# A change to a kernel

A Trainium2 kernel in raw Bass. Each change is traced through the code before it is run; then its result is given, and at the end why.

## The inputs

From the reference program:

~~~python
D_MODEL = 1024
BATCH = 1
SEQ = 512
DEPTH = 1
GRID_W = 64
CTX_LEN = 256
N_HEADS = 16
Q_RANK = 256
KV_RANK = 128
NOPE_DIM = 64
ROPE_DIM = 32
V_DIM = 64
ROPE_THETA = 10000.0
Q_BLOCK = 128
ATTN_SCALE = (NOPE_DIM + ROPE_DIM) ** -0.5
CONV_CH = D_MODEL
CONV_WIDTH = 31
CONV_HALF = CONV_WIDTH // 2
P_HEADS = 8
N_KEYS = 128
N_EXPERTS = N_KEYS * N_KEYS
P_DK = 256
P_TOPK = 16
P_CHUNK = 128
EPS = 1e-6
OFF_Q = 0
OFF_KV = Q_RANK
OFF_CONV = Q_RANK + KV_RANK + ROPE_DIM
OFF_GATE = OFF_CONV + 2 * CONV_CH
N_IN = OFF_GATE + 2 * D_MODEL
DEPTH_2 = 2
N_MIXERS = 2
N_A = (DEPTH_2 + 1) // 2
N_B = DEPTH_2 // 2
A_HEADS = 16
A_QK_DIM = 64
A_V_DIM = 64
A_KV_RANK = 256
IDX_HEADS = 8
IDX_DIM = 64
TOPK_MAX = 256
A_SPLITS = [A_HEADS * A_QK_DIM,
            A_HEADS * A_QK_DIM + A_KV_RANK,
            A_HEADS * A_QK_DIM + A_KV_RANK + IDX_HEADS * IDX_DIM,
            A_HEADS * A_QK_DIM + A_KV_RANK + IDX_HEADS * IDX_DIM + IDX_DIM]
A_IN = A_SPLITS[-1] + IDX_HEADS
def setup_inputs(seed=0):
    out = dict(first_inputs(seed))
    for name, value in second_inputs(seed + 1).items():
        if name != "x":
            out[name + "_2"] = value
    return out
def setup_inputs(seed=0):
    import zlib
    import numpy as np
    out = dict(_drawn_inputs(seed))
    spreads = {}
    factors = {'ctx': 3.555,
     'norm1_g': 5.769,
     'q_norm_g': 8.0,
     'kv_norm_g': 8.0,
     'conv_b': 6.969,
     'conv_ln_g': 5.741,
     'conv_ln_b': 8.0,
     'ada_b_2': 3.517,
     'a_kv_norm_2': 8.0,
     'b_subln_2': 8.0}
    for name, (base, spread) in spreads.items():
        noise = np.random.default_rng([zlib.crc32(name.encode()), seed]).standard_normal(out[name].shape)
        drawn = base * np.exp(spread * noise) if base else spread * noise
        out[name] = __import__('jax').numpy.asarray(drawn.astype(out[name].dtype))
    for name, factor in factors.items():
        out[name] = (out[name] * factor).astype(out[name].dtype)
    return out
~~~

## The kernel

This version passes the check below. Parts that the changes do not touch are left out, as marked.

~~~python
from contextlib import ExitStack
import numpy as np
import concourse.bass as bass
from concourse import mybir
F32 = mybir.dt.float32
F32R = mybir.dt.float32r
U32 = mybir.dt.uint32
ACT = mybir.ActivationFunctionType
ALU = mybir.AluOpType
AX = mybir.AxisListType
P = 128
D = 1024
KC = D // P
T = 512
TC = 256
TB = T // P
KEYS = T + TC
HEADS = 16
PAIRS = HEADS // 2
NOPE, ROPE, VD = 64, 32, 64
QK = NOPE + ROPE
# ... lines 22 to 25 left out
IDX_H = 8
# ... lines 27 to 32 left out
SCALE1 = float(QK) ** -0.5
SCALE2 = 64.0 ** -0.5
IW_SCALE = float(IDX_H) ** -0.5 * 64.0 ** -0.5
ALPHA = 4.0 ** 0.25
LAM_INIT = 0.8 - 0.6 * float(np.exp(-0.3))
BUCKETS = 32
# ... lines 39 to 44 stand in the diff
R_MLA = R_GATE + 4
R_WO = R_MLA + 2
R_PW = R_WO + 2
# ... lines 48 to 63 left out
MOD_UP = 16
MODX_N = 32 + 96
# ... lines 66 to 75 left out
BIAS_Z = 640
def down_round(q):
    if q < 2 * LATE:
# ... lines 79 to 85 stand in the diff
    bias_row_dram = nc.dram_tensor("bias_row_scratch", [HEADS, P, BIAS_Z], F32)
    bias_rows = bias_row_dram.ap()
    with ExitStack() as ctx:
        def sem(name):
            return ctx.enter_context(nc.semaphore(name))
        base = (nc.sbuf_base + 127) // 128 * 128
        def at(kb, name, shape, dt=F32):
            return nc.alloc_sbuf_tensor_at(name, shape, dt, offset=base + int(kb * 1024))
# ... lines 94 to 98 left out
        X = at(56, "X", [P, KC, T])
        RH = at(72, "RH", [P, KC, T], F32R)
        RL = at(88, "RL", [P, KC, T], F32R)
# ... lines 102 to 104 left out
        t_sb = [at(112 + 2 * j, f"t_sb{j}", [P, T]) for j in range(2)]
        f_sb = [at(116 + 2 * j, f"f_sb{j}", [P, T]) for j in range(2)]
        pk = at(120, "pk", [P, PACK])
        ident = at(122.5, "ident", [P, P])
        ones = at(123, "ones", [P, P])
        MOD = at(123.5, "MOD", [P, MOD_UP, 2])
        MODX = at(123.625, "MODX", [P, MODX_N])
# ... lines 112 to 114 left out
        nmax = at(124.4375, "nmax", [P, 2])
        psum_row = at(124.5, "psum_row", [P, 2])
        rrow = at(124.5625, "rrow", [P, 2])
        lam = at(124.625, "lam", [P, 8])
        cvec = at(124.6875, "cvec", [P, 8, 4])
        shift = at(124.8125, "shift", [P, 8])
# ... lines 121 to 127 stand in the diff
        CKL = at(S + 34, "CKL", [P, KEYS], F32R)
        trig_sb = at(S + 37, "trig_sb", [P, T])
        CX = at(S + 39, "CX", [P, KC, TC])
        CH = at(S + 47, "CH", [P, KC, TC], F32R)
        CL = at(S + 55, "CL", [P, KC, TC], F32R)
# ... lines 133 to 141 stand in the diff
        gate_sb = at(S + 33, "gate_sb", [P, KC, T])
        VH = at(S + 49, "VH", [P, KC, T], F32R)
# ... lines 144 to 170 left out
        WH = [at(S + 32 + 8 * j, f"WH{j}", [P, RING, T], F32R) for j in range(2)]
        WL = [at(S + 48 + 8 * j, f"WL{j}", [P, RING, T], F32R) for j in range(2)]
        ge = [at(S + 64 + 2 * j, f"ge{j}", [P, T]) for j in range(RING)]
        wf = [at(S + 72 + 2 * j, f"wf{j}", [P, T]) for j in range(2)]
        KVH = at(S, "KVH", [P, 2, T], F32R)
# ... lines 176 to 205 left out
        ps = ctx.enter_context(nc.psum_tensor("ps", [P, 8, T], F32))
        psf = ps[:].rearrange("p b t -> p (b t)")
        def bank(b, n=T):
            return psf[:, b * T:b * T + n]
# ... lines 210 to 212 left out
        consts_in = sem("consts_in")
        x_in, ctx_in = sem("x_in"), sem("ctx_in")
        landed = [sem(f"landed{j}") for j in range(RING)]
        hi_done, lo_done, unit_done = sem("hi_done"), sem("lo_done"), sem("unit_done")
# ... lines 217 to 226 left out
        x_made = sem("x_made")
        in_evac_a, in_evac_d = sem("in_evac_a"), sem("in_evac_d")
# ... lines 229 to 236 stand in the diff
        tap_done = sem("tap_done")
        wo_evac, pw_evac, out_evac, m_hi = sem("wo_evac"), sem("pw_evac"), sem("out_evac"), sem("m_hi")
# ... lines 239 to 260 left out
        att = [{n: sem(f"{n}_{a}") for n in shared + own}
# ... lines 262 to 275 left out
        def split_hi(act, r, j):
# ... lines 277 to 279 left out
            nc.scalar.activation(w_hi[j][:], raw[j][:], ACT.Copy).then_inc(hi_done, 1)
# ... lines 281 to 286 left out
        def hi_ahead(act, r, j):
            split_hi(act, *ahead(r, j))
        def lo_ahead(dve, r, j):
            split_lo(dve, *ahead(r, j))
        def product(slot, weight_tiles, out_ap, rhs_pairs, start=True, stop=True):
            last = None
            n = len(weight_tiles)
            for x, (k, (rh, rl)) in enumerate(zip(weight_tiles, rhs_pairs)):
                nc.tensor.matmul(out_ap, w_hi[slot][:, k, :], rh, start=start and x == 0, stop=False)
                nc.tensor.matmul(out_ap, w_hi[slot][:, k, :], rl, start=False, stop=False)
                last = nc.tensor.matmul(out_ap, w_lo[slot][:, k, :], rh, start=False,
                                        stop=stop and x == n - 1)
            return last
        def slab(h, l, lo=0, n=8):
# ... lines 301 to 359 left out
        def dve_scaled(dve, tl, src, n, w, hi=None, lo=None):
# ... lines 361 to 366 left out
        def act_affine(act, tl, n, w, func, a, b, hi=None, dst=None, k0=0):
            for k in range(k0, k0 + n):
                g = tl["f"]
                act.wait_ge(norm_t, tl["t"] + 1)
                if hi is not None:
# ... lines 372 to 374 left out
                    nc.scalar.activation(f_sb[g % 2][:, 0:w], t_sb[g % 2][:, 0:w], func, bias=b(k),
                                         scale=a(k)).then_inc(norm_f, 1)
                    tl["lo"] += 1
                else:
                    nc.scalar.activation(dst(k), t_sb[g % 2][:, 0:w], func, bias=b(k),
                                         scale=a(k)).then_inc(norm_f, 1)
# ... lines 381 to 385 left out
        def pe_mean(pe, tl, src, k, made=False, b=5):
# ... lines 387 to 389 left out
            mm = nc.tensor.matmul(bank(b), ones[:], src(k), start=(k == 0), stop=(k == KC - 1))
            if k == KC - 1:
                mm.then_inc(sums_done, 1)
                tl["mean"] += 1
        def dve_centre(dve, tl, src, b=5):
# ... lines 395 to 398 left out
            for k in range(KC):
                nc.vector.tensor_tensor(src(k), src(k), rinv[:], ALU.subtract).then_inc(centred, 1)
# ... lines 401 to 420 left out
        def _(sp):
            def weights(r, j):
                sp.wait_ge(lo_done, RING * r + j + 1 - RING)
                sp.dma_start(raw[j][:].rearrange("p a b -> p (a b)"),
# ... lines 425 to 430 stand in the diff
                if q == 0:
                    sp.dma_start(X[:], x_t).then_inc(x_in, 16)
            sp.dma_start(CX[:], ctx_t).then_inc(ctx_in, 16)
            for j in range(RING):
                sp.dma_start(raw[j][:].rearrange("p a b -> p (a b)"), w_all[j]).then_inc(landed[j], 16)
            sp.dma_start(crow[:], bass.AP(c_rows.tensor, 0, [[0, P], [1, D]])).then_inc(crow_in, 16)
            def modulation(n, slot):
                sp.wait_ge(modx_used, n - 1)
                sp.dma_start(mod_in[slot][:], w_modr[n]).then_inc(mod_landed[slot], 16)
            for x in range(2):
                sp.dma_start(mod_in[x][:], w_modr[x]).then_inc(mod_landed[x], 16)
# ... lines 442 to 481 left out
        def _(pool):
# ... lines 483 to 576 left out
        def act_attention(act, tl, a):
# ... lines 578 to 595 left out
            def exponential(p, n):
                m, b = order(a)[n]
                w = (b + 1) * P
                act.wait_ge(A["mx"], 8 * p + n + 1)
                freed = 8 * p + n - 3 if a == 0 else 4 * p + n // 2 - 1
                if freed > 0:
                    act.wait_ge(A["tp"], freed)
                sc.activation(P2[n % 4][:, 0:w], ss[n % 2][:, 0:w], ACT.Exp,
                              bias=nmax[:, n % 2:n % 2 + 1],
                              accum_out=psum_row[:, n % 2:n % 2 + 1]).then_inc(A["ex"], 1)
            def turned(p, x):
                b = x % 4
                h = x // 4 if a == 0 else p % 2
                act.wait_ge(A["tp"], turns * p + x + 1)
                if b == 0 and p >= (1, 2)[a]:
                    act.wait_ge(A["pv"], 2 * p - 1 + h if a == 0 else p - 1)
                sc.activation(PT2[h][:, 0:b + 1, b * P:(b + 1) * P],
                              bank(4 + x % 2, (b + 1) * P).rearrange("p (c k) -> p c k", k=P),
                              ACT.Copy).then_inc(A["te"], 1)
# ... lines 615 to 638 left out
            for p in range(PAIRS):
                more = p + 1 < PAIRS
# ... lines 641 to 687 left out
        def act_mlp(act, tl, a, r0):
            sc, L = nc.scalar, mlp[a]
            for i in range(2):
                for n in range(16):
# ... lines 692 to 695 left out
                    sc.activation(t_sb[n % 2][:], bank(j), ACT.Relu).then_inc(L["free"], 1)
                    act.wait_ge(L["sq"], 16 * i + n + 1)
                    sc.activation(HH[:, n, :], f_sb[n % 2][:], ACT.Copy).then_inc(L["hh"], 1)
                for n in range(16):
                    hi_ahead(act, r0 + i * 8 + 4 + n // 4, n % 4)
        @block.scalar
# ... lines 702 to 708 stand in the diff
            act_squares(act, tl, xk, KC, T)
            act_root(act, tl, KC, T, 0)
            meet(act, "act", tl)
            act_affine(act, tl, KC, T, ACT.Identity, lambda k: gain[:, k, 0:1],
                       lambda k: MOD[:, k, 0:1], hi=rhk)
            act.wait_ge(ctx_in, 16)
            act_squares(act, tl, lambda k: CX[:, k, :], KC, TC)
# ... lines 716 to 721 left out
            for j in range(RING):
                hi_ahead(act, R_IN, j)
                if j < 2:
                    act.wait_ge(unit_done, j + 1)
                    sc.activation(cqT[:, j, :], bank(j), ACT.Copy).then_inc(in_evac_a, 1)
# ... lines 727 to 747 left out
            for lo, w in ((0, T), (T, TC)):
                act_squares(act, tl, lambda k: ckvT[:, lo:lo + w], 1, w)
                act_root(act, tl, 1, w, 0)
                act_affine(act, tl, 1, w, ACT.Identity, lambda k: col("kv_norm_g"), lambda k: 0.0,
                           hi=lambda k: CKH[:, lo:lo + w])
            for j in range(2):
                act.wait_ge(gate_out[j], 16 * 8)
# ... lines 755 to 800 stand in the diff
            centred_y = act_centred(act, tl)
            def swish(k):
                act_affine(act, tl, 2, T, ACT.Silu, lambda k: col("conv_ln_g", k),
                           lambda k: col("conv_ln_b", k), hi=lambda k: VH[:, k, :], k0=k)
            hi_ahead(act, R_WO, 0)
            act_squares(act, tl, lambda k: yk(k), 4, T, centred_y)
            hi_ahead(act, R_WO, 1)
# ... lines 808 to 820 left out
            act.dma_start(SK[:], sub_keys).then_inc(keys_in, 16)
# ... lines 822 to 824 left out
            for n in range(8):
                hi_ahead(act, R_PW + n // 4, n % 4)
                act.wait_ge(pw_evac, n + 1)
                sc.activation(RH[:, n, :], Mg[:, n, :], ACT.Copy).then_inc(m_hi, 1)
# ... lines 829 to 835 left out
            def scores_out(g):
                act.wait_ge(sc_done, g + 1)
                sc.activation(sc_sb[g][:].rearrange("p b k -> p (b k)"), bank(6 + g % 2),
                              ACT.Copy).then_inc(sc_evac, 1)
            def queries_out(i, r):
                for j in range(RING):
# ... lines 842 to 846 left out
                    sc.activation(qs[g % 2][:], bank(4 + g % 2), ACT.Copy).then_inc(q_ready, 1)
# ... lines 848 to 994 left out
        def dve_mod(dve, slot, times, at_col):
            dve.wait_ge(mod_landed[slot], 16 * times)
            nc.vector.scalar_tensor_tensor(mod_in[slot][:], mod_in[slot][:], 1.0, crow[:], ALU.mult, ALU.mult,
                                           accum_out=at_col).then_inc(modx_used, 1)
# ... lines 999 to 1235 left out
        def dve_mlp(dve, tl, a, r0):
# ... lines 1237 to 1240 left out
            for i in range(2):
                for n in range(16):
# ... lines 1243 to 1249 left out
                    v.tensor_tensor(HL[:, n, :], f_sb[n % 2][:], HH[:, n, :].bitcast(F32),
                                    ALU.subtract).then_inc(L["hl"], 1)
                for n in range(16):
                    lo_ahead(dve, r0 + i * 8 + 4 + n // 4, n % 4)
                    if n % 2:
# ... lines 1255 to 1258 left out
                        else:
                            v.tensor_tensor(Y2[:, d, :], Y2[:, d, :], bank(4 + d % 4), ALU.add).then_inc(L["acc"], 1)
                            dve.drain()
                            v.scalar_tensor_tensor(X[:, d, :], Y2[:, d, :], gain[:, d, 1:2], X[:, d, :],
                                                   ALU.mult, ALU.add).then_inc(x_made, 1)
            dve.drain()
        @block.vector
        def _(dve):
# ... lines 1267 to 1285 left out
            for j in range(RING):
                lo_ahead(dve, R_IN, j)
                if j == 2:
                    dve.wait_ge(unit_done, 3)
                    v.tensor_copy(ckvT[:, 0:T], bank(2))
                    v.tensor_copy(ckvT[:, T:KEYS], bank(5, TC))
                if j == 3:
                    dve.wait_ge(unit_done, 4)
                    v.tensor_tensor(t_sb[0][NOPE:QK], ps[NOPE:QK, 3, :], trig_sb[NOPE:QK], ALU.mult)
# ... lines 1295 to 1302 stand in the diff
                    w = pk[:, bass.ds(c * CONV_W + (_cols["conv_w"] + t), 1)]
                    y = ypad[:, c, t:t + T]
                    acc = f_sb[t % 2]
                    if t == 0:
                        dve.wait_ge(tap_done, 32 * c)
                        ins = v.tensor_scalar(acc[:], y, w, pk[:, bass.ds(c + _cols["conv_b"], 1)],
                                              ALU.mult, ALU.add)
                    elif t == 1:
                        ins = v.tensor_scalar(acc[:], y, w, None, ALU.mult)
                    else:
                        dve.wait_ge(tap_done, 32 * c + t - 1)
                        ins = v.scalar_tensor_tensor(acc[:], y, w, acc[:], ALU.mult, ALU.add)
                    ins.then_inc(tap_done, 1)
            def store_conv(c):
                dve.wait_ge(tap_done, 32 * c + CONV_W)
                v.tensor_tensor(ypad[:, c, 0:T], f_sb[0][:], f_sb[1][:], ALU.add).then_inc(tap_done, 1)
# ... lines 1319 to 1340 left out
            for j in range(RING):
                lo_ahead(dve, R_GATE + 3, j)
            dve_rinv(dve, tl, T)
            dve_scaled(dve, tl, lambda k: cqT[:, k, :], 2, T, lambda k: CQH[:, k, :], lambda k: CQL[:, k, :])
            for lo, w in ((0, T), (T, TC)):
                dve_rinv(dve, tl, w)
# ... lines 1347 to 1395 stand in the diff
            yk = lambda k: ypad[:, k, 0:T]
            vhk = lambda k: VH[:, k, :]
# ... lines 1398 to 1412 left out
            def merged_low(n):
                dve.wait_ge(m_hi, n + 1)
                v.tensor_tensor(RL[:, n, :], Mg[:, n, :], RH[:, n, :].bitcast(F32),
                                ALU.subtract).then_inc(m_lo, 1)
            for n in range(8):
# ... lines 1418 to 1425 left out
                v.tensor_tensor(Mg[:, n, :], Mg[:, n, :], f_sb[0][:], ALU.add).then_inc(pw_evac, 1)
# ... lines 1427 to 1430 left out
            for n in range(8):
                lo_ahead(dve, R_OUT + n // 4, n % 4)
                dve.wait_ge(unit_done, RING * R_OUT + n + 1)
                v.scalar_tensor_tensor(X[:, n, :], bank(n % 4), MODX[:, n:n + 1], X[:, n, :],
                                       ALU.mult, ALU.add).then_inc(out_evac, 1)
# ... lines 1436 to 1716 left out
            def scores(p, n):
                m, b = order(0)[n]
                t = 8 * p + n
                if t == 0:
                    pe.wait_ge(A["q_ev"], PAIRS)
                    pe.wait_ge(A["k_ev"], PAIRS)
                if t == 2:
                    pe.wait_ge(A["vr"], PAIRS)
                if t >= 4:
                    pe.wait_ge(A["mx"], t - 3)
                o, w = 64 * m, (b + 1) * P
                mm(bank(n % 4, w), Qa[o:o + 64, p, b * P:(b + 1) * P], Ka[o:o + 64, p, 0:w],
                   start=True, stop=True).then_inc(A["s"], 1)
            def turn(p, x):
                b, t = x % 4, 8 * p + x
                pe.wait_ge(A["pd"], t + 1)
                if t >= 2:
                    pe.wait_ge(A["te"], t - 1)
                for c in range(b + 1):
                    ins = nc.tensor.transpose(bank(4 + x % 2)[:, c * P:(c + 1) * P],
                                              P2[x % 4][:, c * P:(c + 1) * P], ident[:])
                ins.then_inc(A["tp"], 1)
            def values(p, m):
                pe.wait_ge(A["te"], 8 * p + 4 * m + 4)
                if m == 0 and p >= 2:
                    pe.wait_ge(A["ol"], p - 1)
                rows = slice(64 * m, 64 * m + 64)
                for c in range(TB):
                    ins = mm(ps[rows, 6 + p % 2, c * P:T], Va[p][:, c, rows], PT2[m][:, c, c * P:T],
                             start=(c == 0), stop=(c == TB - 1))
                ins.then_inc(A["pv"], 1)
# ... lines 1748 to 1790 left out
            def scores(p, n):
                m, b = order(1)[n]
                if n == 0:
                    pe.wait_ge(A["q_ev"], p + 1)
                    pe.wait_ge(A["k_ev"], p + 1)
                if 8 * p + n >= 2:
                    pe.wait_ge(A["mx"], 8 * p + n - 1)
                o, w = 64 * m, (b + 1) * P
                mm(bank(n % 2, w), q2[p % 2][o:o + 64, b * P:(b + 1) * P], k2[p % 2][o:o + 64, 0:w],
                   start=True, stop=True).then_inc(A["s"], 1)
            def turn(p, x):
                pe.wait_ge(A["pd"], 4 * p + x + 1)
                if 4 * p + x >= 2:
                    pe.wait_ge(A["te"], 4 * p + x - 1)
                for c in range(x + 1):
                    ins = nc.tensor.transpose(bank(4 + x % 2)[:, c * P:(c + 1) * P],
                                              P2[2 * x % 4][:, c * P:(c + 1) * P], ident[:])
                ins.then_inc(A["tp"], 1)
            def values(p):
                pe.wait_ge(A["te"], 4 * p + 4)
                pe.wait_ge(A["vr"], p + 1)
                if p:
                    pe.wait_ge(A["oh"], p)
                for c in range(TB):
                    ins = mm(ps[:, 6, c * P:T], v2[p % 2][:, c, :], PT2[p % 2][:, c, c * P:T],
                             start=(c == 0), stop=(c == TB - 1))
                ins.then_inc(A["pv"], 1)
# ... lines 1818 to 1881 left out
        def _(pe):
            tl = Tally()
            mm = nc.tensor.matmul
# ... lines 1885 to 1907 left out
            with pe.Fori(0, 4) as i:
# ... lines 1909 to 1911 left out
            pe_sums(pe, tl, 2, T)
            pe_sums(pe, tl, 1, T)
# ... lines 1914 to 1990 stand in the diff
            for n in range(8):
                if n >= 4:
# ... lines 1993 to 2006 left out
            pe.wait_ge(lo_done, RING * R_OUT + 1)
            pe.wait_ge(pw_evac, 5)
            for k in range(8):
                pe.wait_ge(m_lo, k + 1)
                ins = product(0, (k,), bank(0), main[k:k + 1], start=(k == 0), stop=(k == 7))
            ins.then_inc(unit_done, 1)
# ... lines 2013 to 2022 left out
            def scores_of(g):
# ... lines 2024 to 2028 left out
                for b in range(TB):
                    ins = mm(bank(6 + g % 2)[:, b * P:(b + 1) * P], qs[g % 2][:, b * P:(b + 1) * P],
                             SK[:, g, :], start=True, stop=True)
                ins.then_inc(sc_done, 1)
            def queries(i, r):
                for j in range(RING):
                    g = RING * i + j
                    if g >= 2:
                        pe.wait_ge(q_ready, g - 1)
                    if g == 0:
                        pe.wait_ge(root_done, tl["root"])
                        pe_fresh(pe, tl, r, j, 4, main).then_inc(unit_done, 1)
                    else:
                        pe_unit(pe, r, j, 4 + g % 2, main).then_inc(unit_done, 1)
                    if g:
                        scores_of(g - 1)
# ... lines 2045 to 2050 left out
            def down(r, par, q):
                for h in range(2):
                    pe.wait_ge(wl_done, RING * q + 2 * h + 2)
                    pe.wait_ge(lo_done, RING * r + 2 * h + 2)
                    for d in range(8):
# ... lines 2056 to 2060 left out
                        for c in (2 * h, 2 * h + 1):
                            ins = product(c, (d,), bank(4 + d % 4), [(WH[par][:, c, :], WL[par][:, c, :])],
# ... lines 2063 to 2123 left out
            for b in range(TB):
                ins = nc.tensor.transpose(bank(5)[:, b * IDX_H:(b + 1) * IDX_H],
# ... lines 2126 to 2155 left out
def rope_tables():
    rows = T // GRID_W
    r = np.repeat(np.arange(rows), GRID_W)
    c = np.tile(np.arange(GRID_W), rows)
    n = ROPE // 4
    freq = np.float32(10000.0) ** (-np.arange(n, dtype=np.float32) / np.float32(n))
    table = np.zeros((P, T), np.float32)
    for d in range(ROPE):
        ang = (r if d < ROPE // 2 else c).astype(np.float32) * freq[d % n]
        table[NOPE + d] = np.cos(ang)
        table[QK + d] = np.sin(ang) * (-1.0 if d % (2 * n) < n else 1.0)
    return table
# ... lines 2168 to 2176 left out
def kernel(**inputs):
# ... lines 2178 to 2186 left out
    swap = np.arange(ROPE) ^ (ROPE // 4)
    kr = w_in[:, 384:384 + ROPE]
    stream = [tiles(w_in[:, 0:384]), tiles(np.concatenate([zeros(D, NOPE), kr, kr[:, swap]], 1))]
    conv = tiles(w_in[:, 416:416 + 2 * D])
    stream.append(np.stack([conv[0:8], conv[8:16]], 1).reshape(16, P, 8, P))
    stream.append(tiles(w_in[:, 416 + 2 * D:416 + 4 * D]))
# ... lines 2193 to 2199 stand in the diff
    stream += [tiles(a[n][0]) for n in ("w_o_mla", "w_pw", "w_out", "w_pq")]
    up = a["u_experts"][0].reshape(P, P, 8, P).transpose(1, 3, 2, 0)
# ... lines 2202 to 2234 left out
    w_all = np.concatenate(stream, 0).reshape(-1, P, 8 * P)
    assert w_all.shape[0] == RING * (ROUNDS + 1), w_all.shape
    w_mods = tiles(a["w_mod"][0][:, 0:MOD_UP * P]).reshape(MOD_UP, P, 8 * P)
    rest = np.concatenate([a["w_mod"][0][:, MOD_UP * P:], a["ada_w_2"][0], a["ada_w_2"][1]], 1)
    w_modr = rest.T.reshape(MODX_N, P, D)
# ... lines 2240 to 2247 left out
    pack = np.concatenate(parts, 1)
    arrays = {
        "w_all": w_all, "w_mods": w_mods, "w_modr": w_modr,
# ... lines 2251 to 2257 stand in the diff
    }
    arrays = {k: np.ascontiguousarray(v) for k, v in arrays.items()}
# ... lines 2260 to 2262 left out
    build(nc, *aps, out)
# ... lines 2264 to 2266 left out
~~~

## The check

Each version is built for the chip and then run in the instruction-level simulator with its race detector on. The run must end, and the outputs must be finite and agree with the reference within bounds. A version can fail by a data race, a semaphore race, a deadlock, NaN or inf, wrong values, a read of memory that it has not written, or a refusal by the build. The simulator fills memory that was never written with NaN and refuses most reads of bytes that still belong to an earlier tile. The race detector takes semaphore waits and drains, with what follows from them, as order. Queue order serves between TensorE's matmuls and transposes, except in the row-tile case below; on another engine it does not order a compute instruction's write after an earlier compute instruction's read, whatever the distance. It also counts as data races, when nothing orders them, two engines on one PSUM bank and 32-partition quadrant, reads included; two matmuls from different row tiles of one tiling mode into one bank and quadrant; and two Pool instructions in which different Q7 cores both read or both write the same 16 partitions, the cores being counted from each operand's start partition. A wait on an engine's compute instruction covers its earlier compute instructions. Most reads of SBUF or PSUM bytes last written under another tensor's name are refused, padding included.

## Change 1, to the kernel above

~~~diff
--- before.py
+++ after.py
@@ -39,6 +39,7 @@
 GRID_W = 64
 RING = 4
 AHEAD = 3
+BLOCKS = 8 * PAIRS
 R_IN = 0
 R_CONV = 1
 R_GATE = R_CONV + 4
@@ -79,7 +80,7 @@
         return q // 2 if q % 2 == 0 else EARLY + q // 2
     return q - LATE
 SAVED_AT = [q for q in range(CHUNK_ROUNDS) if down_round(q) < EARLY]
-def build(nc, w_all, w_mods, w_modr, c_rows, x_t, ctx_t, pack, trig, sub_keys, rel_bias, bias_hot, b_lambda, out):
+def build(nc, w_all, w_mods, w_modr, c_rows, x_t, ctx_t, pack, trig, trig_q, sub_keys, rel_bias, bias_hot, b_lambda, out):
     gates_dram = nc.dram_tensor("gates_scratch", [16, P, T], F32).ap()
     peer_gate_dram = nc.dram_tensor("peer_gate_scratch", [16, P, P * 32], F32).ap()
     act_dram = nc.dram_tensor("act_scratch", [EARLY, P, RING, T], F32).ap()
@@ -121,7 +122,7 @@
         iota = at(125, "iota", [P, P])
         S = 125.5
         ypad = at(S, "ypad", [P, KC, T + 2 * HALF_W])
-        KT = [at(S + 17 + 3 * m, f"KT{m}", [P, KEYS]) for m in range(2)]
+        KT = [[at(S + kb + 3 * m, f"KT{x}_{m}", [P, KEYS]) for m in range(2)] for x, kb in enumerate((17, 70))]
         CQH = at(S + 23, "CQH", [P, 2, T], F32R)
         CQL = at(S + 27, "CQL", [P, 2, T], F32R)
         CKH = at(S + 31, "CKH", [P, KEYS], F32R)
@@ -133,9 +134,10 @@
         cqT = at(S + 63, "cqT", [P, 2, T])
         ckvT = at(S + 67, "ckvT", [P, KEYS])
         sig = [at(S + 70 + 2 * j, f"sig{j}", [P, T]) for j in range(2)]
-        QT = [at(S + 39 + 2 * m, f"QT{m}", [P, T]) for m in range(2)]
+        QT = [[at(kb + 2 * m, f"QT{x}_{m}", [P, T]) for m in range(2)] for x, kb in enumerate((S + 39, 107))]
         VT = at(S + 43, "VT", [P, KEYS])
-        Vk = at(S + 46, "Vk", [P, 6, P])
+        Vk = [at(kb, f"Vk{x}", [P, 6, P]) for x, kb in enumerate((S + 46, 104))]
+        trig2 = at(S + 80, "trig2", [P, T])
         Pm = [at(S + kb, f"Pm{j}", [P, KEYS]) for j, kb in enumerate((49, 52, 67))]
         PT = at(S + 55, "PT", [P, 6, T])
         Mg = at(S + 17, "Mg", [P, KC, T])
@@ -229,8 +231,7 @@
         sig_done, glu_done = sem("sig_done"), sem("glu_done")
         gate_free = sem("gate_free")
         gate_out = [sem(f"gate_out{j}") for j in range(2)]
-        gen_done, q_evac, k_evac, v_evac, vt_done, v_ready = (
-            sem("gen_done"), sem("q_evac"), sem("k_evac"), sem("v_evac"), sem("vt_done"), sem("v_ready"))
+        gen_mm, gen_out = sem("gen_mm"), sem("gen_out")
         s_done, max_done, exp_done, p_done, tp_done, tp_evac, pv_done, o_hi, o_lo = (
             sem("s_done"), sem("max_done"), sem("exp_done"), sem("p_done"), sem("tp_done"),
             sem("tp_evac"), sem("pv_done"), sem("o_hi"), sem("o_lo"))
@@ -425,6 +426,7 @@
                              w_all[r * RING + j]).then_inc(landed[j], 16)
             sp.dma_start(pk[:], pack).then_inc(consts_in, 16)
             sp.dma_start(trig_sb[:], trig).then_inc(consts_in, 16)
+            sp.dma_start(trig2[:], trig_q).then_inc(consts_in, 16)
             for q in range(4):
                 sp.dma_start(mod_up[q // 2][:, 4 * (q % 2):4 * (q % 2) + 4].rearrange("p m a b -> p m (a b)"),
                              w_mods[4 * q:4 * q + 4].rearrange("m p x -> p m x")).then_inc(up_in[q], 16)
@@ -702,7 +704,7 @@
         def _(act):
             tl = Tally()
             sc = nc.scalar
-            act.wait_ge(consts_in, 32)
+            act.wait_ge(consts_in, 48)
             sc.activation(cvec[:].rearrange("p a b -> p (a b)"), col("c", 0, 32), ACT.Silu).then_inc(cvec_done, 1)
             act.wait_ge(consts_made, 1)
             act.wait_ge(x_in, 16)
@@ -755,46 +757,61 @@
             act.wait_ge(crow_in, 16)
             sc.activation(crow[:], crow[:], ACT.Silu).then_inc(crow_done, 1)
             meet(act, "act", tl)
-            def keys_values(i, pp):
-                p = i * 4 + pp
-                act.wait_ge(gen_done, 4 * p + 1)
-                act.wait_ge(s_done, 8 * p)
-                sc.activation(KT[0][0:NOPE, :], psf[0:NOPE, 0:KEYS], ACT.Copy)
-                sc.activation(KT[1][0:NOPE, :], psf[NOPE:P, 0:KEYS], ACT.Copy).then_inc(k_evac, 1)
-                act.wait_ge(gen_done, 4 * p + 2)
-                act.wait_ge(vt_done, p)
-                sc.activation(VT[:], bank(2, KEYS), ACT.Copy).then_inc(v_evac, 1)
-            with act.Fori(0, 2) as i:
-                for pp in range(4):
-                    p = i * 4 + pp
-                    hi_ahead(act, R_MLA + i, pp)
-                    if pp == 0:
-                        keys_values(i, 0)
-                    act.wait_ge(vt_done, p + 1)
-                    act.wait_ge(pv_done, 2 * p)
-                    sc.activation(Vk[:].rearrange("p c k -> p (c k)"), bank(4, KEYS),
-                                  ACT.Copy).then_inc(v_ready, 1)
-                    def turned(n):
-                        act.wait_ge(tp_done, 8 * p + n + 1)
-                        if n == 0 or n == 4:
-                            act.wait_ge(pv_done, 2 * p + n // 4)
-                        sc.activation(PT[:, :, (n % 4) * P:(n % 4 + 1) * P],
-                                      bank(4, KEYS).rearrange("p (c k) -> p c k", c=6),
-                                      ACT.Copy).then_inc(tp_evac, 1)
-                    for n in range(8):
-                        act.wait_ge(max_done, 8 * p + n + 1)
-                        act.wait_ge(tp_done, 8 * p + max(n - 2, 0))
-                        sc.activation(Pm[n % 3][:], bank(2 * (n % 2), KEYS), ACT.Exp,
-                                      bias=nmax[:, n % 2:n % 2 + 1],
-                                      accum_out=psum_row[:, n % 2:n % 2 + 1]).then_inc(exp_done, 1)
-                        if n >= 2:
-                            turned(n - 2)
-                    turned(6)
-                    turned(7)
-                    if pp < 3:
-                        keys_values(i, pp + 1)
-                    act.wait_ge(pv_done, 2 * p + 2)
-                    sc.activation(RH[:, p, :], bank(6), ACT.Copy).then_inc(o_hi, 1)
+            def piece_out(p, k, b):
+                act.wait_ge(gen_mm, 8 * p + k + 1)
+                x = p % 2
+                if k == 0:
+                    sc.activation(KT[x][0][0:NOPE, 0:T], psf[0:NOPE, b * T:b * T + T], ACT.Copy)
+                    ins = sc.activation(KT[x][1][0:NOPE, 0:T], psf[NOPE:P, b * T:b * T + T], ACT.Copy)
+                elif k == 1:
+                    sc.activation(KT[x][0][0:NOPE, T:KEYS], psf[0:NOPE, b * T:b * T + TC], ACT.Copy)
+                    ins = sc.activation(KT[x][1][0:NOPE, T:KEYS], psf[NOPE:P, b * T:b * T + TC], ACT.Copy)
+                elif k == 3:
+                    sc.activation(QT[x][0][0:NOPE], psf[0:NOPE, b * T:b * T + T], ACT.Copy, scale=SCALE1)
+                    ins = sc.activation(QT[x][1][0:NOPE], psf[NOPE:P, b * T:b * T + T], ACT.Copy, scale=SCALE1)
+                elif k == 4:
+                    ins = sc.activation(VT[:, 0:T], bank(b), ACT.Copy)
+                elif k == 5:
+                    ins = sc.activation(VT[:, T:KEYS], bank(b, TC), ACT.Copy)
+                elif k == 6:
+                    ins = sc.activation(Vk[x][:, 0:4, :].rearrange("p c k -> p (c k)"), bank(b), ACT.Copy)
+                else:
+                    ins = sc.activation(Vk[x][:, 4:6, :].rearrange("p c k -> p (c k)"), bank(b, TC), ACT.Copy)
+                ins.then_inc(gen_out, 1)
+            def exponential(t):
+                act.wait_ge(max_done, t + 1)
+                if t >= 3:
+                    act.wait_ge(tp_done, 2 * (t - 2))
+                sc.activation(Pm[t % 3][:], bank(2 * (t % 2), KEYS), ACT.Exp, bias=nmax[:, t % 2:t % 2 + 1],
+                              accum_out=psum_row[:, t % 2:t % 2 + 1]).then_inc(exp_done, 1)
+            def turned(t, x):
+                act.wait_ge(tp_done, 2 * t + x + 1)
+                if t % 4 == 0 and t:
+                    act.wait_ge(pv_done, t // 2 - 1 + x)
+                b = t % 4
+                sc.activation(PT[:, 3 * x:3 * x + 3, b * P:(b + 1) * P],
+                              bank(4 + x, 3 * P).rearrange("p (c k) -> p c k", c=3), ACT.Copy).then_inc(tp_evac, 1)
+            def heads_out(p):
+                act.wait_ge(pv_done, 4 * p + 4)
+                sc.activation(RH[:, p, :], bank(6), ACT.Copy).then_inc(o_hi, 1)
+            for k in (0, 1, 3, 4, 5, 6, 7):
+                piece_out(0, k, k)
+            exponential(0)
+            exponential(1)
+            for t in range(BLOCKS):
+                p, n = t // 8, t % 8
+                turned(t, 0)
+                turned(t, 1)
+                if t + 2 < BLOCKS:
+                    exponential(t + 2)
+                if n == 0 and p:
+                    piece_out(p, 7, 7)
+                    heads_out(p - 1)
+                if n == 1:
+                    hi_ahead(act, R_MLA + p // RING, p % RING)
+                if n and n != 3 and p + 1 < PAIRS:
+                    piece_out(p + 1, n - 1, 7)
+            heads_out(PAIRS - 1)
             meet(act, "act", tl)
             act.dma_start(gate_sb[:], gates_dram[0:8].rearrange("k p t -> p k t")).then_inc(gate_in, 16)
             yk = lambda k: ypad[:, k, 0:T]
@@ -1295,8 +1312,8 @@
                     v.tensor_tensor(t_sb[1][NOPE:QK], ps[QK:P, 3, :], trig_sb[QK:P], ALU.mult)
                     dve.drain()
                     for m in range(2):
-                        v.tensor_tensor(KT[m][NOPE:QK, 0:T], t_sb[0][NOPE:QK], t_sb[1][NOPE:QK], ALU.add)
-                        v.tensor_copy(KT[m][NOPE:QK, T:KEYS], ps[NOPE:QK, 6, 0:TC])
+                        v.tensor_tensor(KT[0][m][NOPE:QK, 0:T], t_sb[0][NOPE:QK], t_sb[1][NOPE:QK], ALU.add)
+                        v.tensor_copy(KT[0][m][NOPE:QK, T:KEYS], ps[NOPE:QK, 6, 0:TC])
                     dve.drain().then_inc(in_evac_d, 1)
             def taps(c, lo, hi):
                 for t in range(lo, min(hi, CONV_W)):
@@ -1347,49 +1364,70 @@
                 dve_scaled(dve, tl, lambda k: ckvT[:, lo:lo + w], 1, w, lambda k: CKH[:, lo:lo + w],
                            lambda k: CKL[:, lo:lo + w])
             meet(dve, "dve", tl)
-            with dve.Fori(0, 2) as i:
-                for pp in range(4):
-                    p = i * 4 + pp
-                    lo_ahead(dve, R_MLA + i, pp)
-                    def queries(m):
-                        dve.wait_ge(gen_done, 4 * p + 3 + m)
-                        v.tensor_scalar(QT[m][0:NOPE], ps[0:NOPE, 7, :], SCALE1, None, ALU.mult)
-                        v.scalar_tensor_tensor(t_sb[0][NOPE:QK], ps[NOPE:QK, 7, :], SCALE1,
-                                               trig_sb[NOPE:QK], ALU.mult, ALU.mult)
-                        v.scalar_tensor_tensor(t_sb[1][NOPE:QK], ps[QK:P, 7, :], SCALE1,
-                                               trig_sb[QK:P], ALU.mult, ALU.mult)
-                        dve.drain()
-                        v.tensor_tensor(QT[m][NOPE:QK], t_sb[0][NOPE:QK], t_sb[1][NOPE:QK],
-                                        ALU.add).then_inc(q_evac, 1)
-                    def normalised(n):
-                        dve.wait_ge(exp_done, 8 * p + n + 1)
-                        v.reciprocal(rrow[:, n % 2:n % 2 + 1], psum_row[:, n % 2:n % 2 + 1])
-                        dve.drain()
-                        v.tensor_scalar(Pm[n % 3][:], Pm[n % 3][:], rrow[:, n % 2:n % 2 + 1], None,
-                                        ALU.mult).then_inc(p_done, 1)
-                    def low_part(p):
-                        dve.wait_ge(o_hi, p + 1)
-                        v.tensor_tensor(RL[:, p, :], bank(6), RH[:, p, :].bitcast(F32),
-                                        ALU.subtract).then_inc(o_lo, 1)
-                    dve.wait_ge(s_done, 8 * p)
-                    queries(0)
-                    if pp:
-                        low_part(p - 1)
-                    queries(1)
-                    for n in range(8):
-                        dve.wait_ge(s_done, 8 * p + n + 1)
-                        v.tensor_reduce(nmax[:, n % 2:n % 2 + 1], bank(2 * (n % 2), KEYS), AX.X, ALU.max,
-                                        negate=True).then_inc(max_done, 1)
-                        if n:
-                            normalised(n - 1)
-                        taps(i + 6, 8 * pp + n, 8 * pp + n + 1)
-                        if n % 2:
-                            x = 4 * pp + n // 2
-                            dve_mod(dve, x % 2, i * 8 + (x // 2 + 1), MODX[:, bass.ds(i * 16 + x, 1)])
-                    normalised(7)
-                    if pp == 3:
-                        low_part(p)
-                        store_conv(i + 6)
+            def rotated(p, b):
+                dve.wait_ge(gen_mm, 8 * p + 3)
+                v.scalar_tensor_tensor(t_sb[0][0:NOPE], ps[0:NOPE, b, :], SCALE1, trig2[0:NOPE], ALU.mult, ALU.mult)
+                v.scalar_tensor_tensor(t_sb[1][0:NOPE], ps[NOPE:P, b, :], SCALE1, trig2[NOPE:P], ALU.mult, ALU.mult)
+                dve.drain()
+                for m in range(2):
+                    rows = slice(ROPE * m, ROPE * m + ROPE)
+                    ins = v.tensor_tensor(QT[p % 2][m][NOPE:QK], t_sb[0][rows], t_sb[1][rows], ALU.add)
+                ins.then_inc(gen_out, 1)
+            def largest(t):
+                dve.wait_ge(s_done, t + 1)
+                v.tensor_reduce(nmax[:, t % 2:t % 2 + 1], bank(2 * (t % 2), KEYS), AX.X, ALU.max,
+                                negate=True).then_inc(max_done, 1)
+            def normalised(t):
+                dve.wait_ge(exp_done, t + 1)
+                v.reciprocal(rrow[:, t % 2:t % 2 + 1], psum_row[:, t % 2:t % 2 + 1])
+                dve.drain()
+                v.tensor_scalar(Pm[t % 3][:], Pm[t % 3][:], rrow[:, t % 2:t % 2 + 1], None,
+                                ALU.mult).then_inc(p_done, 1)
+            def low_part(p):
+                dve.wait_ge(o_hi, p + 1)
+                v.tensor_tensor(RL[:, p, :], bank(6), RH[:, p, :].bitcast(F32), ALU.subtract).then_inc(o_lo, 1)
+            def conv_taps(p, lo, hi):
+                taps(6 + p // 4, 8 * (p % 4) + lo, 8 * (p % 4) + hi)
+            def mod_sum(p, y):
+                n = 4 * p + y
+                dve_mod(dve, n % 2, n // 2 + 1, MODX[:, n:n + 1])
+            for m in range(2):
+                v.tensor_copy(KT[1][m][NOPE:QK], KT[0][m][NOPE:QK])
+            rotated(0, 2)
+            largest(0)
+            largest(1)
+            normalised(0)
+            for t in range(BLOCKS):
+                p, n = t // 8, t % 8
+                more = p + 1 < PAIRS
+                if t + 1 < BLOCKS:
+                    normalised(t + 1)
+                if n == 0:
+                    mod_sum(p, 0)
+                    conv_taps(p, 0, 2)
+                elif n == 1 and p:
+                    low_part(p - 1)
+                elif n == 2:
+                    lo_ahead(dve, R_MLA + p // RING, p % RING)
+                elif n == 3:
+                    mod_sum(p, 1)
+                elif n == 4:
+                    if more:
+                        rotated(p + 1, 7)
+                elif n == 5:
+                    mod_sum(p, 3)
+                elif n >= 6:
+                    conv_taps(p, n, n + 1)
+                if t + 2 < BLOCKS:
+                    largest(t + 2)
+                if n == 0:
+                    conv_taps(p, 2, 4)
+                elif n == 4:
+                    conv_taps(p, 4, 6)
+                    mod_sum(p, 2)
+                if n == 7 and p % 4 == 3:
+                    store_conv(6 + p // 4)
+            low_part(PAIRS - 1)
             dve.drain()
             v.tensor_tensor(MODX[:, 0:MLA_MODS], MODX[:, 0:MLA_MODS], col("b_mod", MOD_UP, MLA_MODS), ALU.add)
             meet(dve, "dve", tl)
@@ -1914,77 +1952,81 @@
             pe_sums(pe, tl, 1, TC)
             meet(pe, "pe", tl)
             cq = slab(CQH, CQL, 0, 2)
-            def generated(i, pp):
-                p = i * 4 + pp
-                pe.wait_ge(lo_done, RING * (R_MLA + i) + pp + 1)
-                for x in range(2):
-                    b = 2 * x
-                    pe.wait_ge(exp_done, 8 * p - 1 + x if pp else 8 * p)
-                    product(pp, (4 + x,), bank(b), [(CKH[:, 0:T], CKL[:, 0:T])])
-                    product(pp, (4 + x,), bank(b + 1, TC),
-                            [(CKH[:, T:KEYS], CKL[:, T:KEYS])]).then_inc(gen_done, 1)
-            def first_queries(i, pp):
-                product(pp, (0, 1), bank(7), cq).then_inc(gen_done, 1)
-            with pe.Fori(0, 2) as i:
-                for pp in range(4):
-                    p = i * 4 + pp
-                    if pp == 0:
-                        generated(i, 0)
-                        first_queries(i, 0)
-                    pe.wait_ge(q_evac, 2 * p + 1)
-                    product(pp, (2, 3), bank(7), cq).then_inc(gen_done, 1)
-                    pe.wait_ge(v_evac, p + 1)
-                    pe.wait_ge(tp_evac, 8 * p)
-                    for c in range(6):
-                        ins = nc.tensor.transpose(bank(4, KEYS)[:, c * P:(c + 1) * P],
+            def piece(p, k, b):
+                pp = p % RING
+                if p:
+                    pe.wait_ge(gen_out, 8 * p + k)
+                if k == 0:
+                    pe.wait_ge(lo_done, RING * R_MLA + p + 1)
+                if k in (0, 4):
+                    ins = product(pp, (4 + k // 4,), bank(b), [(CKH[:, 0:T], CKL[:, 0:T])])
+                elif k in (1, 5):
+                    ins = product(pp, (4 + k // 4,), bank(b, TC), [(CKH[:, T:KEYS], CKL[:, T:KEYS])])
+                elif k == 2:
+                    ins = product(pp, (2, 3), bank(b), cq)
+                elif k == 3:
+                    ins = product(pp, (0, 1), bank(b), cq)
+                else:
+                    if k == 6:
+                        pe.wait_ge(gen_out, 8 * p + 6)
+                    for c in range(4) if k == 6 else range(4, 6):
+                        ins = nc.tensor.transpose(bank(b)[:, c % 4 * P:(c % 4 + 1) * P],
                                                   VT[:, c * P:(c + 1) * P], ident[:])
                         if c == 0:
                             ins.then_inc(unit_done, 1)
-                    ins.then_inc(vt_done, 1)
-                    def scores(n):
-                        m, b = n // 4, n % 4
-                        if n == 0:
-                            pe.wait_ge(k_evac, p + 1)
-                            pe.wait_ge(q_evac, 2 * p + 1)
-                        elif n == 4:
-                            pe.wait_ge(q_evac, 2 * p + 2)
-                        if n >= 2:
-                            pe.wait_ge(exp_done, 8 * p + n - 1)
-                        q = QT[m][0:QK, b * P:(b + 1) * P]
-                        o = 2 * (n % 2)
-                        mm(bank(o), q, KT[m][0:QK, 0:T], start=True, stop=True)
-                        mm(bank(o + 1, TC), q, KT[m][0:QK, T:KEYS], start=True, stop=True).then_inc(s_done, 1)
-                    def turn(n):
-                        pe.wait_ge(p_done, 8 * p + n + 1)
-                        if n == 0:
-                            pe.wait_ge(v_ready, p + 1)
-                        else:
-                            pe.wait_ge(tp_evac, 8 * p + n)
-                        for c in range(6):
-                            ins = nc.tensor.transpose(bank(4, KEYS)[:, c * P:(c + 1) * P],
-                                                      Pm[n % 3][:, c * P:(c + 1) * P], ident[:])
-                        ins.then_inc(tp_done, 1)
-                    def values(m):
-                        pe.wait_ge(tp_evac, 8 * p + 4 * m + 4)
-                        if m == 0:
-                            pe.wait_ge(o_lo, p)
-                        for c in range(6):
-                            ins = mm(ps[VD * m:VD * m + VD, 6, :], Vk[:, c, VD * m:VD * m + VD],
-                                     PT[:, c, :], start=(c == 0), stop=(c == 5))
-                        ins.then_inc(pv_done, 1)
-                    for n in range(8):
-                        scores(n)
-                        if n >= 2:
-                            turn(n - 2)
-                        if n == 6:
-                            values(0)
-                    turn(6)
-                    if pp < 3:
-                        generated(i, pp + 1)
-                    turn(7)
-                    if pp < 3:
-                        first_queries(i, pp + 1)
-                    values(1)
+                ins.then_inc(gen_mm, 1)
+            def scores(t):
+                p, m, b = t // 8, t // 4 % 2, t % 4
+                if t % 8 == 0:
+                    pe.wait_ge(gen_out, 8 * p + 4 if p else 8)
+                if t >= 2:
+                    pe.wait_ge(exp_done, t - 1)
+                q = QT[p % 2][m][0:QK, b * P:(b + 1) * P]
+                o = 2 * (t % 2)
+                mm(bank(o), q, KT[p % 2][m][0:QK, 0:T], start=True, stop=True)
+                mm(bank(o + 1, TC), q, KT[p % 2][m][0:QK, T:KEYS], start=True, stop=True).then_inc(s_done, 1)
+            def turn(t, x):
+                pe.wait_ge(p_done, t + 1)
+                if t:
+                    pe.wait_ge(tp_evac, 2 * t - 1 + x)
+                for c in range(3):
+                    ins = nc.tensor.transpose(bank(4 + x)[:, c * P:(c + 1) * P],
+                                              Pm[t % 3][:, (3 * x + c) * P:(3 * x + c + 1) * P], ident[:])
+                ins.then_inc(tp_done, 1)
+            def values(h, x):
+                p, m = h // 2, h % 2
+                pe.wait_ge(tp_evac, 8 * h + 7 + x)
+                if m == 0 and x == 0:
+                    pe.wait_ge(gen_out, 8 * p + 8)
+                    if p:
+                        pe.wait_ge(o_lo, p)
+                for c in range(3 * x, 3 * x + 3):
+                    ins = mm(ps[VD * m:VD * m + VD, 6, :], Vk[p % 2][:, c, VD * m:VD * m + VD],
+                             PT[:, c, :], start=(c == 0), stop=(c == 5))
+                ins.then_inc(pv_done, 1)
+            for k in range(8):
+                piece(0, k, k)
+            scores(0)
+            scores(1)
+            for t in range(BLOCKS):
+                p, n = t // 8, t % 8
+                if n % 4 == 0 and t:
+                    values(t // 4 - 1, 0)
+                    turn(t, 0)
+                    scores(t + 2)
+                    values(t // 4 - 1, 1)
+                    turn(t, 1)
+                else:
+                    turn(t, 0)
+                    turn(t, 1)
+                    if t + 2 < BLOCKS:
+                        scores(t + 2)
+                if n == 0 and p:
+                    piece(p, 7, 7)
+                if n and p + 1 < PAIRS:
+                    piece(p + 1, n - 1, 7)
+            values(HEADS - 1, 0)
+            values(HEADS - 1, 1)
             meet(pe, "pe", tl)
             tl["lo"] += KC + KC + 4
             pe_means(pe, tl, lambda k: ypad[:, k, 0:T])
@@ -2193,7 +2235,9 @@
     uq = a["w_uq"][0].reshape(2, P, HEADS, QK)
     uq = np.concatenate([uq, uq[..., NOPE:][..., swap]], -1)
     ukv = a["w_ukv"][0].reshape(P, PAIRS, 2, NOPE + VD)
-    pair = [uq[:, :, 0::2].transpose(2, 1, 0, 3), uq[:, :, 1::2].transpose(2, 1, 0, 3),
+    even, odd = uq[:, :, 0::2].transpose(2, 1, 0, 3), uq[:, :, 1::2].transpose(2, 1, 0, 3)
+    pair = [np.concatenate([even[..., 0:NOPE], odd[..., 0:NOPE]], -1),
+            np.concatenate([even[..., NOPE:QK], odd[..., NOPE:QK], even[..., QK:P], odd[..., QK:P]], -1),
             ukv[..., 0:NOPE].reshape(P, PAIRS, 1, P).transpose(1, 0, 2, 3),
             ukv[..., NOPE:].reshape(P, PAIRS, 1, P).transpose(1, 0, 2, 3), zeros(PAIRS, P, 2, P)]
     stream.append(np.concatenate(pair, 2))
@@ -2251,7 +2295,7 @@
         "c_rows": np.concatenate([a["c"].reshape(1, D), a["c_2"].reshape(1, D)], 0),
         "x_t": a["x"][0].T.reshape(8, P, T).transpose(1, 0, 2),
         "ctx_t": a["ctx"][0].T.reshape(8, P, TC).transpose(1, 0, 2),
-        "pack": pack, "trig": rope_tables(),
+        "pack": pack, "trig": rope_tables(), "trig_q": rope_tables()[np.repeat([2, 2, 3, 3], 32) * 32 + np.tile(np.arange(32), 4)],
         "sub_keys_t": a["sub_keys"][0].reshape(16, NK, P).transpose(2, 0, 1),
         "rel_bias": a["rel_bias_2"], "bias_hot": bias_one_hot(),
         "b_lambda": a["b_lambda_2"].reshape(1, 256),
~~~

### Trace

1. Hunks in order.
   - `BLOCKS` = 64. A DRAM operand `trig_q` is added.
   - KT becomes two sets, at S+17 and S+70. QT gets a second set at 107 and Vk one at 104. `trig2` is placed at S+80.
   - `gen_mm` and `gen_out` replace six semaphores. SP loads `trig2`, and ACT waits `consts_in` 48.
   - The ACT, DVE and PE bodies of the first attention are unrolled over t = 0..63. Scores use banks 0-3, turns 4 and 5, values 6, pieces 7.
   - The w_uq packing is regrouped, and the input dictionary gains `trig_q`.

2. Space. S = 125.5, so KT set 1 is 195.5 to 201.5 KiB and `trig2` ends at 207.5 KiB plus base. The value of the base is not printed, so the exact sum against the limit cannot be formed. Vk1 fills 104 to 107 and QT1 107 to 111, between RL's end (88+16 = 104) and `t_sb` at 112. The definitions that may share 104 to 112, and any at S+76 to S+82, are left out. `sig` at S+70 belongs to an earlier phase, closed by the `meet` calls that precede the new loops.

3. `trig2`: is it loaded before use? There are three DMAs of 16 each, and ACT waits 48 before `cvec_done` and the later meet that DVE also joins. `rotated` runs after that meet. Whether another engine still waits for 32 on `consts_in` is in lines left out.

4. Weights. Tiles 0,1 of a pair hold even nope and odd nope, 64+64 columns. Tiles 2,3 hold even rope, odd rope, even swapped, odd swapped, 32 each. Piece 3 uses `(0, 1)`: rows 0-63 are head m=0 and rows 64-127 head m=1, as `piece_out` k=3 reads. Piece 2 uses `(2, 3)`. The `trig_q` rows come out 64-95, 64-95, 96-127, 96-127, so `trig2[0:64]` is cos twice and `trig2[64:128]` sin twice. `t_sb[0][rows]` + `t_sb[1][rows]` with rows 0:32 or 32:64 gives each head its rotation. Both SBUF inputs start in one quadrant, and each `scalar_tensor_tensor` has one PSUM and one SBUF tensor. Scaling is applied once on each path.

5. `gen_out` is incremented by ACT and DVE: can a wait pass on the wrong increments? For pair 0, DVE's piece 2 may finish anywhere among ACT's 0, 1, 3, 4 and 5, but `pe.wait_ge(gen_out, 8 * p + 6)` needs 6 and pieces 6 and 7 are not yet issued, so all six are in. The wait for 8 needs all eight. For p ≥ 1, piece k waits `8 * p + k`, hence every earlier piece; at p=1, k=3 that is 11, which includes DVE's piece 2. The increments are serial there, and the question has only one answer.

6. Bank 7 and the first banks. Pair 0 puts piece k in bank k; `scores(0)` waits 8, so banks 0 to 7 are evacuated before reuse. Later pieces rewrite bank 7 only after the previous evacuation.

7. Scores and softmax.
   - `scores(t)` waits `exp_done` t-1, which is exponential(t-2) in the same banks; that in turn waited for `largest(t-2)`.
   - `largest(t)` rewrites `nmax` after the same chain.
   - `exponential(t)` rewrites `psum_row[t%2]`. DVE runs normalised(t-1) before `largest(t)`, so `max_done` t+1 covers the read in normalised(t-2).
   - Pm has three slots. At t=3, `tp_done` 2 means both halves of turn 0; at t=63 it is 122, both halves of turn 60.
   - `rrow` reuse two steps later has the drain of the intervening `normalised` between.

8. Turns. turn(t,x) waits `tp_evac` 2t-1+x, exactly turned(t-1,x): t=1 gives 1 and 2, t=63 gives 125 and 126. Turn 0 is covered by the wait for 8. `turned` at t=4 waits `pv_done` 1 and 2, and at t=60 29 and 30, matching both halves of the previous head. `values(h,x)` waits 8h+7+x: head 0 gives 7 and 8, head 15 gives 127 and 128.

9. Bank 6. The values of pair p begin at t=8p+4 behind `o_lo` p. ACT reads after `pv_done` 4p, and DVE reads after `o_hi`. The last `heads_out` waits 32, the total. The read and write windows are disjoint.

10. Double buffers. Pieces of pair p overwrite set p%2, last used by pair p-2. The last scores of p-2 are issued at t=8(p-2)+5, and Vk's last reader, values(2(p-2)+1,1), at t=8(p-1). Piece 0 of p is issued at 8(p-1)+1 and piece 6 at 8(p-1)+7. The Trainium skill's PSUM page says matmuls start and complete in program order, so `gen_mm` covers those readers. VT is single: piece_out(p,4) waits a matmul issued after the previous pair's transposes. The KT[1] rope rows come from copies ahead of `rotated(0)`, whose `gen_out` covers them.

11. Deadlock at a middle pair, p=3, t=28. PE runs values(6,0), turn(28,0), scores(30), values(6,1), turn(28,1), then piece(4,3), waiting 35. DVE at t=28 runs normalised(29), fed by ACT's trip t=27, then `rotated(4,7)`, whose matmuls PE issued at t=27. ACT turns 28, then needs largest(30), which DVE reaches after `rotated`. At n=0, ACT's piece_out(p,7) needs PE's piece issued at the end of that trip, and PE needs only what ACT and DVE do in earlier trips. At n=1 DVE's `low_part(p-1)` needs `heads_out` from ACT's n=0. The start needs `gen_out` 8, fed without scores. No cycle appears.

12. Weight stream. `unit_done` still rises once per pair, at c == 0 after all products. `hi_ahead` comes at n=1 and `lo_ahead` at n=2, eight each. piece(p,0) waits `lo_done` p+1 beyond the base, supplied trips earlier.

13. Taps per pair are 2+2+2+1+1 = 8. The fourth pair ends at tap 30 and stores at n=7. Modulation indices run 4p+0,1,2,3 in order, each with the former slot and count. `t_sb` rewrites in `rotated` are separated by drains in `normalised`.

14. The removed waits (`q_evac`, `k_evac`, `v_evac`, `vt_done`, `v_ready`) are replaced by `gen_out` and `gen_mm` waits, among them `gen_out` 8p+4 for scores (8 for pair 0) and 8p+8 for values. Later waits on `tp_done` or `pv_done`, whose totals doubled, appear in no printed line.

15. Weighing. No printed line leads to a fault. The riskiest new access is ACT refilling the alternate KT, QT and Vk sets while PE works; `act.wait_ge(gen_mm, 8 * p + k + 1)` closes it. The remaining doubt is the placement at 104 to 111 and S+80, beside unprinted tensors. The forecast is a pass.

Verdict before the run: it passes the check (chance of passing: 77 in 100).

### Result

The version passed the check. It also gave the right result on a Trainium2 chip.

## Why change 1 passed

A near version deadlocked:

~~~text
DeadlockException: Deadlock detected!
simulate(): machine quiescent with 20 timeline(s) still parked — deadlock:
  Core 0: DVE waits for ACT, ACT waits for DVE.
  The program has branches, so an instruction said to be still to come may never run.
  Core 0: DVE is stuck at I-6927 (TensorTensor, kernel.py:284): hi_done (Sem107) is 39 and must be >= 40. ACT I-1413 (Activation, kernel.py:281) would add 1, but comes 3
~~~

From that version to this one:

~~~diff
--- before.py
+++ after.py
@@ -808,5 +808,5 @@
                     piece_out(p, 7, 7)
                     heads_out(p - 1)
-                if n == 2:
+                if n == 1:
                     hi_ahead(act, R_MLA + p // RING, p % RING)
                 if n and n != 3 and p + 1 < PAIRS:
~~~

The easiest place to break is where ACT and DVE wait for each other in the unrolled loop. At n == 2, DVE runs `normalised(t + 1)`, then `lo_ahead(...)`, which waits for a high part, and only afterwards `largest(t + 2)`. ACT, in the same trip, runs `exponential(t + 2)`, which waits `max_done` t+3, before it reaches any `hi_ahead`.

The line `if n == 1:` puts the high part into the trip before, after that trip's `exponential`. There ACT has needed only `largest(t + 1)`, which DVE issues before the `lo_ahead`.

With `if n == 2:` the cycle closes. ACT's `exponential(4)` needs `max_done` 5, and `largest(4)` stands behind the `lo_ahead` that needs ACT's `hi_ahead`, itself behind `exponential(4)`.

The message fits the first pair. The printed constants give R_MLA = 9, and if the unprinted `ahead` looks `AHEAD = 3` tiles on, the weight tile is 36 + 3 = 39, so the high-part count needed is 40. The message has `hi_done` at 39, needing 40, with DVE at a TensorTensor and ACT's Activation still to come. The message says that ACT waits for DVE but does not name the wait; by the code ACT cannot pass `exponential(4)` while DVE stands before `largest(4)`. The rule that a wait blocks what follows on its engine rests on the Trainium skill's PSUM page, which calls the ScalarE and VectorE queues strict FIFO.

The trace in hindsight. The forecast was right. Step 11 made the deadlock argument but tried t=28 and the n=0 and n=1 links; it left out n=2, where the order of `hi_ahead` and `lo_ahead` decides. Step 12 noted "`hi_ahead` comes at n=1 and `lo_ahead` at n=2" only as a count, so the closing line was seen but not tested against `largest(t + 2)`. Step 15 named the double buffers as the riskiest place, not this pairing. Steps 2 and 3 left the overlap of 104 to 111 and S+80 and other `consts_in` waits open on left-out lines, and the space total open on the base's unprinted value; the simulator pass settles them for the simulator, and the right chip result is reported separately. Step 12's "supplied trips earlier" also rested on the unprinted `ahead`.

To carry over. When helper work is spread over the trips of an unrolled loop on two engines, check for each trip that a producer call does not sit behind a wait for something its consumer engine issues only after consuming it; run every distinct trip number, not one middle trip.
